# A change to a kernel

A Trainium2 kernel in Tile. Each change is traced through the code before it is run; then its result is given, and at the end why.

## The inputs

From the reference program:

~~~python
D_MODEL = 2048
BATCH = 1
SEQ = 512
DEPTH = 1
DEC_BATCH = 8
DEC_SEQ = 4
PAST_LEN = 2048
PAGE_SIZE = 128
HEAD_DIM = 64
D_CONV = D_MODEL // 2
N_HEADS = (D_MODEL // 2) // HEAD_DIM
D_ATTN = N_HEADS * HEAD_DIM
D_MIX = D_CONV + D_ATTN
CONV_A_WIDTH = 31
DIL_PATTERNS = ((128, 1), (512, 4), (2048, 16))
WIN_MAX = max(w for w, _ in DIL_PATTERNS)
ROPE_THETA = 10000.0
D_FF = 5632
FFN_CONV_WIDTH = 3
EPS = 1e-6
NEG_INF = -1e30
kernel_name = 'hymba_conformer_dilated_convffn_step'
_drawn_inputs = setup_inputs
def setup_inputs(seed: int = 0) -> dict:
    key = jax.random.key(seed)
    ks = jax.random.split(key, 26)
    def nrm(k, shape, s):
        return jax.random.normal(k, shape, jnp.float32) * s
    wb = min(WIN_MAX, PAST_LEN)
    L = DEPTH
    return {
        'x_prompt': nrm(ks[0], (BATCH, SEQ, D_MODEL), 1.0),
        'x_sample': nrm(ks[1], (DEC_BATCH, DEC_SEQ, D_MODEL), 1.0),
        'cache_win_k': nrm(ks[2], (L, DEC_BATCH, wb, N_HEADS, HEAD_DIM), 1.0),
        'cache_win_v': nrm(ks[3], (L, DEC_BATCH, wb, N_HEADS, HEAD_DIM), 1.0),
        'state_conv_a': nrm(ks[4], (L, DEC_BATCH, CONV_A_WIDTH - 1, D_CONV), 0.5),
        'state_ffn_conv': nrm(ks[5], (L, DEC_BATCH, FFN_CONV_WIDTH - 1, 2 * D_FF), 0.5),
        'c_prompt': nrm(ks[6], (BATCH, D_MODEL), 1.0),
        'c_sample': nrm(ks[7], (DEC_BATCH, D_MODEL), 1.0),
        'norm_mix_g': 1.0 + nrm(ks[8], (L, D_MODEL), 0.02),
        'norm_ffn_g': 1.0 + nrm(ks[9], (L, D_MODEL), 0.02),
        'w_ada': nrm(ks[10], (L, D_MODEL, 6 * D_MODEL), 0.5 * D_MODEL ** -0.5),
        'b_ada': nrm(ks[11], (L, 6 * D_MODEL), 0.02),
        'w_in': nrm(ks[12], (L, D_MODEL, 2 * D_CONV + 3 * D_ATTN), D_MODEL ** -0.5),
        'conv_a_w': nrm(ks[13], (L, CONV_A_WIDTH, D_CONV), CONV_A_WIDTH ** -0.5),
        'conv_a_b': nrm(ks[14], (L, D_CONV), 0.02),
        'ln_a_g': 1.0 + nrm(ks[15], (L, D_CONV), 0.02),
        'ln_a_b': nrm(ks[16], (L, D_CONV), 0.02),
        'q_norm_g': 1.0 + nrm(ks[17], (L, HEAD_DIM), 0.02),
        'k_norm_g': 1.0 + nrm(ks[18], (L, HEAD_DIM), 0.02),
        'w_out': nrm(ks[19], (L, D_MIX, D_MODEL), D_MIX ** -0.5),
        'w_up': nrm(ks[20], (L, D_MODEL, 2 * D_FF), D_MODEL ** -0.5),
        'ffn_conv_w': nrm(ks[21], (L, FFN_CONV_WIDTH, 2 * D_FF), FFN_CONV_WIDTH ** -0.5),
        'ffn_conv_b': nrm(ks[22], (L, 2 * D_FF), 0.02),
        'w_down': nrm(ks[23], (L, D_FF, D_MODEL), D_FF ** -0.5),
    }
def setup_inputs(seed=0):
    import zlib
    import numpy as np
    out = dict(_drawn_inputs(seed))
    spreads = {}
    factors = {'norm_mix_g': 2.77,
     'norm_ffn_g': 2.921,
     'conv_a_b': 8.0,
     'ln_a_g': 8.0,
     'ln_a_b': 8.0,
     'q_norm_g': 8.0,
     'k_norm_g': 2.839,
     'ffn_conv_b': 8.0}
    for name, (base, spread) in spreads.items():
        noise = np.random.default_rng([zlib.crc32(name.encode()), seed]).standard_normal(out[name].shape)
        drawn = base * np.exp(spread * noise) if base else spread * noise
        out[name] = __import__('jax').numpy.asarray(drawn.astype(out[name].dtype))
    for name, factor in factors.items():
        out[name] = (out[name] * factor).astype(out[name].dtype)
    return out
~~~

## The kernel

This version passes the check below.

~~~python
from collections import deque
from contextlib import ExitStack
from functools import partial
from itertools import chain
import numpy as np
import concourse.bass as bass
import concourse.tile as tile
from concourse import mybir
F32 = mybir.dt.float32
F32R = mybir.dt.float32r
AF = mybir.ActivationFunctionType
ALU = mybir.AluOpType
AX = mybir.AxisListType
PSUM = bass.MemoryType.PSUM
P = 128
D = 2048
KT = D // P
SEQ = 512
DB = 8
DT = 4
HALF = 272
HP = 256
HS = 16
N_HEADS = 16
HD = 64
NP = N_HEADS // 2
DC = 1024
CT = DC // P
W_CONV = 31
D_FF = 5632
FT = D_FF // P
UT = 2 * FT
PAST = 2048
EPS = 1e-6
NEG = -1e30
PATTERNS = ((128, 1), (512, 4), (2048, 16))
NOLD = 896
NKEY = NOLD + DB * DT
USEG = 2 + SEQ
UW = USEG + DB * (2 + DT)
UN = UW - 2
CHUNK = 4
NCHUNK = FT // CHUNK
RAW_W = 3
RAW_S = 4
W_BUFS = 5
T_BUFS = 4
RATE = 1.85
TAPS = 4
SIDE2 = 4
SIDE3 = 1.4
ADA_STAGES = ([(q, 4 + q) for q in range(4)] + [(8, 9), (10, 11)] +
              [(12 + q, 16 + q) for q in range(4)] + [(20, 21), (22, 23)])
D2D = (PAST - DT) * DC // 8
OFF_IDENT, OFF_ONES, OFF_BLK = 0, 128, 256
OFF_HMASK = 384
C_SMALL = 392
C_ROPE = 2 * 2 * HALF
C_PM = 4 * P
C_SM = NKEY
def sample_positions():
    pos = np.arange(PAST)
    keep = (pos >= PAST - 512) | (pos % 16 < DT)
    return pos[keep]
def log_mult(delta):
    m = np.zeros(delta.shape, np.int64)
    for window, dil in PATTERNS:
        m += (delta >= 0) & (delta <= window) & (delta % dil == 0)
    return np.where(m > 0, 8.0 * np.log(np.maximum(m, 1)), NEG).astype(np.float32)
def token_positions():
    s = np.tile(PAST + np.arange(DT), DB // 2)
    return np.concatenate([np.arange(256), s, np.arange(256, 512), s])
def constants():
    small = np.zeros((P, C_SMALL), np.float32)
    small[:, OFF_IDENT:OFF_IDENT + P] = np.eye(P)
    small[:, OFF_ONES:OFF_ONES + P] = 1.0
    small[:, OFF_BLK:OFF_BLK + P] = np.kron(np.eye(2), np.ones((HD, HD)))
    rows = np.arange(P)
    small[:, OFF_HMASK:OFF_HMASK + 8] = ((rows // DT) % 8)[:, None] == np.arange(8)[None, :]
    half = HD // 2
    inv = np.float32(10000.0) ** (-np.arange(half, dtype=np.float32) / np.float32(half))
    ang = inv.astype(np.float32)[:, None] * token_positions().astype(np.float32)[None, :]
    cos, sin = np.cos(ang).astype(np.float32), np.sin(ang).astype(np.float32)
    rope = np.concatenate([np.tile(cos, (4, 1)), np.tile(np.concatenate([-sin, sin]), (2, 1))], axis=1)
    q = np.arange(P)
    pm = np.concatenate([log_mult(128 * (3 - b) + q[:, None] - q[None, :]) for b in range(4)], axis=1)
    t = rows % DT
    old = log_mult(PAST + t[:, None] - sample_positions()[None, :])
    b = rows // 16
    kb, kt = np.arange(DB * DT) // DT, np.arange(DB * DT) % DT
    new = np.where(b[:, None] == kb[None, :], log_mult(t[:, None] - kt[None, :]), np.float32(NEG))
    sm = np.concatenate([old, new], axis=1)
    return small, rope.astype(np.float32), pm.astype(np.float32), sm.astype(np.float32)
def build(ctx, tc, A):
    nc = tc.nc
    def pool(name, bufs=1, space=None, side=None, to=ctx):
        kw = {"name": name, "bufs": bufs}
        if space is not None:
            kw["space"] = space
        if side is not None:
            kw["side"] = side
        return to.enter_context(tc.tile_pool(**kw))
    pers = pool("pers")
    wp = pool("wp")
    hlp = pool("hlp")
    halfp = pool("halfp", bufs=2)
    ps_main = pool("ps_main", bufs=2, space=PSUM)
    def f32(p, shape, name, **kw):
        return p.tile(shape, F32, name=name, **kw)
    def main_ps():
        return ps_main.tile([P, 2, 512], F32, name="acc")
    def halves(t):
        return t[:, :, 0:HALF]
    def pv(t):
        return t[:, :, 0:HP]
    def sv(t):
        return t[:, :, HP:HALF]
    def sv4(t):
        return t[:, :, HP:HALF].rearrange("p c (b t) -> p c b t", t=DT)
    def strided(view, dims):
        return bass.AP(view.tensor, view.offset, [list(view.ap[0])] + dims)
    def per_batch(ap):
        return ap.rearrange("p (c b o) -> p c b o", c=2, o=1).broadcast_to([P, 2, DB // 2, DT])
    small = f32(pers, [P, C_SMALL], "small")
    nc.scalar.dma_start(small, A["c_small"])
    ident = small[:, OFF_IDENT:OFF_IDENT + P]
    ones = small[:, OFF_ONES:OFF_ONES + P]
    blk = small[:, OFF_BLK:OFF_BLK + P]
    hmask = small[:, OFF_HMASK:OFF_HMASK + 8]
    cin = f32(pers, [P, KT, 9], "cin")
    nc.scalar.dma_start(cin, A["cT"])
    params = f32(pers, [P, 96 + 2 * KT + 2], "params")
    nc.scalar.dma_start(params, A["params"])
    b_ada = params[:, 0:96]
    g_mix = params[:, 96:96 + KT]
    g_ffn = params[:, 96 + KT:96 + 2 * KT]
    cw = f32(pers, [P, CT, W_CONV + 3], "cw")
    nc.scalar.dma_start(cw, A["conv_a"])
    qkg = f32(pers, [P, 4], "qkg")
    nc.scalar.dma_start(qkg, A["qk_g"])
    eps_t = f32(pers, [P, 1], "eps_t")
    nc.vector.memset(eps_t, EPS)
    modT = f32(pers, [P, 96, 9], "modT")
    SH1, SC1, G1, SH2, SC2, G2 = (16 * i for i in range(6))
    silc = cin
    silu_ins = nc.scalar.activation(silc, cin, AF.Silu).ins
    def raw_tile():
        return wp.tile([P, 1024], F32, name="raw_s", bufs=RAW_S)
    def load_w(src):
        raw = wp.tile([P, 1024], F32, name="raw_w", bufs=RAW_W)
        ins = nc.sync.dma_start(raw, src).ins
        return raw.rearrange("p (u a m) -> p u a m", u=2, m=P), ins
    def split_w(r3):
        hi = wp.tile([P, 4, P], F32R, name="whi", bufs=3)
        lo = wp.tile([P, 4, P], F32R, name="wlo", bufs=3)
        split(hi, lo, r3)
        return hi, lo
    def mm3(out, whi, wlo, xhi, xlo, start, stop):
        prods = ((whi, xhi), (whi, xlo), (wlo, xhi))
        for i, (w, x) in enumerate(prods):
            for c in range(2):
                nc.tensor.matmul(out[:, c, 0:HALF], lhsT=w, rhs=x[:, c, :],
                                 start=start and i == 0, stop=stop and i == 2)
    def mm_unit(out, src, xhi, xlo, k0, start, stop):
        raw, ins = load_w(src)
        for u in range(2):
            hi, lo = split_w(raw[:, u])
            for a in range(4):
                k = 4 * u + a
                mm3(out, hi[:, a, :], lo[:, a, :], xhi[:, k0 + k], xlo[:, k0 + k],
                    start and k == 0, stop and k == 7)
        return ins
    def mm_pair_unit(outs, src, xhi, xlo, k0, start, stop):
        raw, _ = load_w(src)
        for u in range(2):
            hi, lo = split_w(raw[:, u])
            for a in range(4):
                k = 2 * u + a // 2
                mm3(outs[a % 2], hi[:, a, :], lo[:, a, :], xhi[:, k0 + k], xlo[:, k0 + k],
                    start and k == 0, stop and k == 3)
    def run(*gens):
        for g in gens:
            for _ in g:
                pass
    background = deque()
    pend = [iter(())]
    def tick(n):
        for _ in range(min(n, len(background))):
            background.popleft()()
    def interleave(main, side, rate, bg):
        due = 0.0
        for n, _ in enumerate(main):
            tick(bg)
            if n % 2:
                next(pend[0], None)
            due += rate
            while due >= 1.0:
                due -= 1.0
                next(side, None)
    def ada_stage(psp, tmp, s):
        ps = psp.tile([P, 512], F32, name="x", bufs=1)
        for kt in range(KT):
            t = raw_tile()
            nc.sync.dma_start(t, A["w_ada"][s, kt])
            for j in range(4):
                nc.tensor.matmul(ps[32 * j:32 * j + 9, 0:256], lhsT=silc[:, kt, :],
                                 rhs=t[:, 256 * j:256 * j + 256], start=kt == 0, stop=kt == KT - 1)
            yield
        st = tmp.tile([P, 256], F32, name="ast", bufs=1)
        nc.gpsimd.memset(st, 0.0)
        for j in range(4):
            nc.scalar.copy(st[32 * j:32 * j + 9, 0:256], ps[32 * j:32 * j + 9, 0:256])
        pt = psp.tile([P, 512], F32, name="m")
        for q in range(2):
            nc.tensor.transpose(pt[:, q * P:(q + 1) * P], st[:, q * P:(q + 1) * P], ident)
        pt_v = pt[:, 0:256].rearrange("p (s j x) -> p j s x", s=2, x=32)
        for u in range(2):
            t0 = 4 * ADA_STAGES[s][u]
            nc.vector.tensor_tensor(
                modT[:, t0:t0 + 4, :].rearrange("p (j s) r -> p j s r", j=2),
                pt_v[:, 2 * u:2 * u + 2, :, 0:9],
                b_ada[:, t0:t0 + 4].rearrange("p (j s o) -> p j s o", j=2, o=1).broadcast_to([P, 2, 2, 9]),
                op=ALU.add)
    def scale_fold(base, gains, k0, n):
        m = modT[:, base + k0:base + k0 + n, :]
        nc.vector.scalar_tensor_tensor(
            m, m, 1.0, gains[:, k0:k0 + n].rearrange("p (k o) -> p k o", o=1).broadcast_to([P, n, 9]),
            op0=ALU.add, op1=ALU.mult)
    def wtile(tmp):
        return tmp.tile([P, 2, HALF], F32, name="w", bufs=W_BUFS)
    def newton(dst, r, v, tmp, add, mul):
        a = wtile(tmp)
        nc.vector.scalar_tensor_tensor(a, v, add, r, op0=ALU.add, op1=ALU.mult)
        nc.vector.scalar_tensor_tensor(a, a, mul, r, op0=ALU.mult, op1=ALU.mult)
        nc.vector.scalar_tensor_tensor(dst, a, 1.5, r, op0=ALU.add, op1=ALU.mult)
    def rstd_from(ps, n, tmp, dst):
        r = wtile(tmp)
        nc.scalar.activation(r, halves(ps), AF.Ln, bias=eps_t[:, 0:1], scale=1.0 / n)
        nc.scalar.activation(r, r, AF.Exp, scale=-0.5)
        newton(dst, r, halves(ps), tmp, n * EPS, -0.5 / n)
    def sumsq(acc, src, tmp, first):
        if first:
            nc.scalar.activation(acc, src, AF.Square)
        else:
            sq = wtile(tmp)
            nc.scalar.activation(sq, src, AF.Square)
            nc.vector.tensor_tensor(acc, acc, sq, op=ALU.add)
    def ones_sum(ps, w, src, start=True, stop=True):
        for c in range(2):
            nc.tensor.matmul(ps[:, c, 0:HALF], lhsT=w, rhs=src[:, c, :], start=start, stop=stop)
    def modulated(xk, rstd, sc, sh, hi, lo, tmp):
        xn = wtile(tmp)
        nc.vector.tensor_tensor(xn, xk, rstd, op=ALU.mult)
        nc.scalar.activation(pv(xn), pv(xn), AF.Identity, bias=modT[:, sh, 0:1], scale=modT[:, sc, 0:1])
        nc.vector.tensor_tensor(sv4(xn), sv4(xn), per_batch(modT[:, sc, 1:9]), op=ALU.mult)
        nc.vector.tensor_tensor(sv4(xn), sv4(xn), per_batch(modT[:, sh, 1:9]), op=ALU.add)
        nc.scalar.copy(hi, xn)
        nc.vector.tensor_tensor(lo, xn, hi.bitcast(F32), op=ALU.subtract)
    def gated_add(dst, ps, gate, tmp):
        nc.vector.scalar_tensor_tensor(pv(dst), pv(ps), modT[:, gate, 0:1], pv(dst),
                                       op0=ALU.mult, op1=ALU.add)
        t = tmp.tile([P, 2, HS], F32, name="tg")
        nc.vector.tensor_tensor(t.rearrange("p c (b t) -> p c b t", t=DT), sv4(ps),
                                per_batch(modT[:, gate, 1:9]), op=ALU.mult)
        nc.vector.tensor_tensor(sv(dst), sv(dst), t, op=ALU.add)
    def split(hi, lo, src):
        nc.scalar.copy(hi, src)
        nc.vector.tensor_tensor(lo, src, hi.bitcast(F32), op=ALU.subtract)
    def hl_tiles():
        return (hlp.tile([P, KT, 2, HALF], F32R, name="hhi"), hlp.tile([P, KT, 2, HALF], F32R, name="hlo"))
    def half_tile():
        return halfp.tile([P, 8, 2, HALF], F32, name="half")
    mid = ctx.enter_context(ExitStack())
    psm = pool("psm", bufs=3, space=PSUM, to=mid)
    with tc.issue_after(silu_ins):
        nc.scalar.preload_act_table_set("natural_log_exp_and_others")
    b1 = mid.enter_context(ExitStack())
    wk = pool("wk", bufs=4, to=b1)
    w_in = A["w_in"]
    rope = f32(wk, [P, 2, 2, HALF], "rope", bufs=1)
    pm = f32(wk, [P, C_PM], "pm", bufs=1)
    mixO = mixA = None
    qs = f32(pers, [P, NP, 2, HS], "qs")
    kn = f32(pers, [P, NP, 2, HS], "kn")
    vn = f32(pers, [P, NP, 2, HS], "vn")
    r1 = mid.enter_context(ExitStack())
    part = f32(pool("partp", to=r1, side="right"), [P, 6, 2, HALF], "part")
    def qkr_tile():
        return wk.tile([P, 2, HALF], F32, name="qkr", bufs=4)
    xh = [half_tile(), half_tile()]
    for i in range(4):
        nc.sync.dma_start(xh[i // 2][:, 4 * (i % 2):4 * (i % 2) + 4], A["xT"][:, 4 * i:4 * i + 4])
    ssum = qkr_tile()
    for k in range(KT):
        sumsq(ssum, xh[k // 8][:, k % 8], wk, k == 0)
    rstd1 = qkr_tile()
    ps = main_ps()
    ones_sum(ps, ones, ssum)
    rstd_from(ps, D, wk, rstd1)
    hhi, hlo = hl_tiles()
    nc.scalar.dma_start(rope, A["c_rope"])
    nc.scalar.dma_start(pm, A["c_pm"])
    for s in range(4):
        run(ada_stage(psm, wk, s))
        scale_fold(SC1, g_mix, 4 * s, 4)
        for k in range(4 * s, 4 * s + 4):
            modulated(xh[k // 8][:, k % 8], rstd1, SC1 + k, SH1 + k, hhi[:, k], hlo[:, k], wk)
        for i in range(3):
            pss = [main_ps(), main_ps()]
            mm_pair_unit(pss, A["w_in0"][i, s], hhi, hlo, 4 * s, True, True)
            for j in range(2):
                dst = part[:, 2 * i + j]
                if s == 0:
                    nc.scalar.copy(dst, halves(pss[j]))
                else:
                    nc.vector.tensor_tensor(dst, halves(pss[j]), dst, op=ALU.add)
    mixO = half_tile()
    def qk_tile(src, n, dst_new, hp):
        sq = wtile(wk)
        nc.scalar.activation(sq, src, AF.Square)
        qg = wtile(wk)
        for s in range(4):
            a, b = 32 * s, 32 * (s ^ 1)
            nc.scalar.copy(qg[a:a + 32], src[b:b + 32])
        r = wtile(wk)
        ss = []
        for c in range(2):
            s_ps = psm.tile([P, 512], F32, name="m")
            nc.tensor.matmul(s_ps[:, 0:HALF], lhsT=blk, rhs=sq[:, c, :], start=True, stop=True)
            nc.scalar.activation(r[:, c], s_ps[:, 0:HALF], AF.Ln, bias=eps_t[:, 0:1], scale=1.0 / HD)
            ss.append(s_ps)
        nc.scalar.activation(r, r, AF.Exp, scale=-0.5)
        for c in range(2):
            nc.vector.scalar_tensor_tensor(sq[:, c], ss[c][:, 0:HALF], HD * EPS, r[:, c], op0=ALU.add, op1=ALU.mult)
        out = qkr_tile()
        nc.vector.scalar_tensor_tensor(out, src, qkg[:, n:n + 1], rope[:, 0], op0=ALU.mult, op1=ALU.mult)
        nc.vector.scalar_tensor_tensor(qg, qg, qkg[:, 2 + n:3 + n], rope[:, 1], op0=ALU.mult, op1=ALU.mult)
        nc.vector.scalar_tensor_tensor(sq, sq, -0.5 / HD, r, op0=ALU.mult, op1=ALU.mult)
        nc.vector.scalar_tensor_tensor(r, sq, 1.5, r, op0=ALU.add, op1=ALU.mult)
        nc.vector.tensor_tensor(out, out, qg, op=ALU.add)
        nc.vector.tensor_tensor(out, out, r, op=ALU.mult)
        nc.gpsimd.tensor_copy(dst_new[:, hp], sv(out))
        return out
    def attn_prompt(hp, qr, kr, vt):
        for qi in range(4):
            n = P * (qi + 1)
            pts = []
            for par in range(2):
                rows = slice(HD * par, HD * par + HD)
                s_ps = psm.tile([P, 512], F32, name="m")
                lq = qr[rows, qi // 2, P * (qi % 2):P * (qi % 2) + P]
                if qi == 3:
                    nc.tensor.matmul(s_ps, lhsT=lq, rhs=kr[rows, :, 0:HP], start=True, stop=True)
                else:
                    n0 = min(n, HP)
                    nc.tensor.matmul(s_ps[:, 0:n0], lhsT=lq, rhs=kr[rows, 0, 0:n0], start=True, stop=True)
                    if qi == 2:
                        nc.tensor.matmul(s_ps[:, HP:n], lhsT=lq, rhs=kr[rows, 1, 0:P], start=True, stop=True)
                p = wk.tile([P, 512], F32, name="t2k", bufs=T_BUFS)
                st = wk.tile([P, 3], F32, name="st", bufs=8)
                nc.vector.tensor_tensor_reduce(p[:, 0:n], s_ps[:, 0:n], pm[:, 512 - n:512], scale=1.0,
                                               scalar=-3.0e38, op0=ALU.add, op1=ALU.max, accum_out=st[:, 0:1])
                nc.vector.tensor_scalar(st[:, 1:2], st[:, 0:1], -0.125, None, op0=ALU.mult)
                nc.scalar.activation(p[:, 0:n], p[:, 0:n], AF.Exp, bias=st[:, 1:2], scale=0.125, accum_out=st[:, 2:3])
                nc.vector.reciprocal(st[:, 0:1], st[:, 2:3])
                nc.vector.tensor_scalar(p[:, 0:n], p[:, 0:n], st[:, 0:1], None, op0=ALU.mult)
                t_ps = psm.tile([P, 512], F32, name="m")
                for kj in range(qi + 1):
                    nc.tensor.transpose(t_ps[:, P * kj:P * kj + P], p[:, P * kj:P * kj + P], ident)
                pt = wk.tile([P, 512], F32, name="t2k", bufs=T_BUFS)
                nc.scalar.copy(pt[:, 0:n], t_ps[:, 0:n])
                pts.append(pt)
            o_ps = psm.tile([P, 512], F32, name="m")
            for kj in range(qi + 1):
                for par in range(2):
                    rows = slice(HD * par, HD * par + HD)
                    nc.tensor.matmul(o_ps[rows, 0:P], lhsT=vt[:, kj, rows],
                                     rhs=pts[par][:, P * kj:P * kj + P], start=kj == 0, stop=kj == qi,
                                     skip_group_check=True)
            nc.scalar.copy(mixO[:, hp, qi // 2, P * (qi % 2):P * (qi % 2) + P], o_ps[:, 0:P])
            yield
    def project(t):
        if t < 6:
            return part[:, t]
        ps = main_ps()
        mm_unit(ps, w_in[t, 0], hhi, hlo, 0, True, False)
        yield
        mm_unit(ps, w_in[t, 1], hhi, hlo, 8, False, True)
        src = wtile(wk)
        nc.scalar.copy(src, halves(ps))
        yield
        return src
    def qkv(hp):
        src = yield from project(3 * hp)
        qr = qk_tile(src, 0, qs, hp)
        src = yield from project(3 * hp + 1)
        kr = qk_tile(src, 1, kn, hp)
        nc.scalar.dma_start(A["o_k_p"][hp], pv(kr))
        vT = yield from project(3 * hp + 2)
        nc.scalar.dma_start(A["o_v_p"][hp], pv(vT))
        nc.gpsimd.tensor_copy(vn[:, hp], sv(vT))
        run(pend[0])
        vt = wk.tile([P, 4, P], F32, name="vt", bufs=1)
        t_ps = psm.tile([P, 512], F32, name="m")
        for kj in range(4):
            nc.tensor.transpose(t_ps[:, P * kj:P * kj + P],
                                vT[:, kj // 2, P * (kj % 2):P * (kj % 2) + P], ident)
        nc.scalar.copy(vt.rearrange("p a b -> p (a b)"), t_ps)
        pend[0] = attn_prompt(hp, qr, kr, vt)
        yield
    def finish_attention():
        yield from pend[0]
    def ada_rest(stages, psp, tmp):
        for s in stages:
            yield from ada_stage(psp, tmp, s)
    def gate_tile(ps_g):
        sig = wtile(wk)
        sig_ins = nc.scalar.activation(sig, halves(ps_g), AF.Sigmoid).ins
        with tc.issue_after(sig_ins):
            nc.scalar.preload_act_table_set("natural_log_exp_and_others")
        return sig
    def conv_tile(i, ps_v, sig):
        g_p = r2p.tile([P, 30 + SEQ], F32, name="g_p", bufs=2)
        g_s = r2p.tile([P, DB, 30 + DT], F32, name="g_s", bufs=2)
        nc.gpsimd.memset(g_p[:, 0:30], 0.0)
        nc.scalar.dma_start(g_s, A["state_a"][i])
        nc.vector.tensor_tensor(g_p[:, 30:].rearrange("p (c n) -> p c n", c=2), pv(ps_v), pv(sig), op=ALU.mult)
        nc.vector.tensor_tensor(g_s.rearrange("p (c b) w -> p c b w", c=2)[:, :, :, 30:],
                                sv4(ps_v), sv4(sig), op=ALU.mult)
        acc = mixA[:, i]
        pa = pv(acc)
        def win(j):
            return g_p[:, j:j + SEQ].rearrange("p (c n) -> p c n", c=2)
        def tap(j):
            nc.vector.scalar_tensor_tensor(pa, win(j), cw[:, i, j:j + 1], pa, op0=ALU.mult, op1=ALU.add)
        def sample(c):
            pr = wk.tile([P, 4, DT, W_CONV + 1], F32, name="t2k", bufs=T_BUFS)
            win_s = strided(g_s[:, 4 * c:4 * c + 4, :], [[30 + DT, 4], [1, DT], [1, W_CONV]])
            taps = cw[:, i, 0:W_CONV].rearrange("p (a o j) -> p a o j", a=1, o=1).broadcast_to([P, 4, DT, W_CONV])
            nc.vector.tensor_tensor(pr[:, :, :, 0:W_CONV], win_s, taps, op=ALU.mult)
            nc.vector.tensor_reduce(sv4(acc)[:, c], pr[:, :, :, 0:W_CONV], axis=AX.X, op=ALU.add)
            if c:
                nc.vector.tensor_scalar(sv(acc), sv(acc), cw[:, i, W_CONV:W_CONV + 1], None, op0=ALU.add)
                nc.scalar.dma_start(A["o_ca_s"][i], g_s)
        nc.scalar.activation(pa, win(0), AF.Identity, bias=cw[:, i, W_CONV:W_CONV + 1], scale=cw[:, i, 0:1])
        nc.scalar.dma_start(A["o_ca_p"][i], g_p[:, SEQ:])
        background.extend(partial(sample, c) for c in range(2))
        background.extend(partial(tap, j) for j in range(1, W_CONV))
    def conv_group(i):
        sig = None
        for t in (1, 0):
            ps = main_ps()
            for h in range(2):
                mm_unit(ps, w_in[24 + 2 * i + t, h], hhi, hlo, 8 * h, h == 0, h == 1)
                if h and t:
                    sig = gate_tile(ps)
                elif h:
                    conv_tile(i, ps, sig)
                yield
    hk = NOLD // 2
    def attn_sample(j):
        vnew = r2p.tile([DB * DT, 2, 256], F32, name="vnew")
        t_ps = psm.tile([P, 512], F32, name="m")
        for n in range(2):
            nc.tensor.transpose(t_ps[0:32, P * n:P * n + P], vn[:, 2 * j + n].rearrange("p c n -> p (c n)"), ident)
        for n in range(2):
            nc.scalar.copy(vnew[:, n], t_ps[0:32, 0:256])
        qb = r2p.tile([P, DB, 2, 32], F32, name="qb")
        nc.gpsimd.memset(qb, 0.0)
        for n in range(2):
            for par in range(2):
                rows = slice(HD * par, HD * par + HD)
                for o in range(2):
                    col = 16 * o + (2 * n + par) * DT
                    nc.gpsimd.tensor_copy(qb.rearrange("p (b o) n x -> p b o n x", o=2)[rows, :, o, n, col:col + DT],
                                          qs[rows, 2 * j + n].rearrange("p c (b o t) -> p (c b) o t", o=2, t=DT)[:, :, o])
        p = r2p.tile([P, NKEY], F32, name="p")
        st = wk.tile([P, 6], F32, name="sst", bufs=2)
        for h in range(2):
            w = hk + 32 * h
            s_ps = psm.tile([P, 512], F32, name="x", bufs=1)
            for o in range(2):
                for n in range(2):
                    ks = []
                    for u in range(2):
                        t = raw_tile()
                        nc.sync.dma_start(t[:, 0:2 * hk], A["kT_c"][j, h, o, n, u])
                        ks += [t[:, 0:hk], t[:, hk:2 * hk]]
                    for g in range(4):
                        nc.tensor.matmul(s_ps[32 * g:32 * g + 32, 0:hk], lhsT=qb[:, 2 * g + o, n, :],
                                         rhs=ks[g], start=o == 0 and n == 0, stop=o == 1 and n == 1,
                                         skip_group_check=True)
                    if h:
                        for g in range(4):
                            nc.tensor.matmul(s_ps[32 * g:32 * g + 32, hk:w], lhsT=qb[:, 2 * g + o, n, :],
                                             rhs=kn[:, 2 * j + n].rearrange("p c n -> p (c n)"),
                                             start=False, stop=o == 1 and n == 1, skip_group_check=True)
                yield
            nc.vector.tensor_tensor_reduce(p[:, h * hk:h * hk + w], s_ps[:, 0:w], smk[:, h * hk:h * hk + w], scale=1.0,
                                           scalar=st[:, 0:1] if h else -3.0e38, op0=ALU.add, op1=ALU.max,
                                           accum_out=st[:, 2 * h:2 * h + 1])
        nc.vector.tensor_scalar(st[:, 3:4], st[:, 2:3], -0.125, None, op0=ALU.mult)
        nc.scalar.activation(p, p, AF.Exp, bias=st[:, 3:4], scale=0.125, accum_out=st[:, 4:5])
        nc.vector.reciprocal(st[:, 5:6], st[:, 4:5])
        nc.vector.tensor_scalar(p, p, st[:, 5:6], None, op0=ALU.mult)
        yield
        o_ps = psm.tile([P, 512], F32, name="x", bufs=1)
        for kt in range(8):
            w = P if kt < 7 else 32
            if kt % 4 == 0:
                t_ps = psm.tile([P, 512], F32, name="m")
                for q in range(4):
                    wq = P if kt + q < 7 else 32
                    nc.tensor.transpose(t_ps[0:wq, P * q:P * q + P], p[:, P * (kt + q):P * (kt + q) + wq], ident)
                pT = wk.tile([P, 512], F32, name="t2k", bufs=T_BUFS)
                if kt == 0:
                    nc.scalar.copy(pT, t_ps)
                else:
                    nc.scalar.copy(pT[:, 0:384], t_ps[:, 0:384])
                    nc.scalar.copy(pT[0:32, 384:512], t_ps[0:32, 384:512])
            rhs = []
            for u in range(2):
                if kt < 7:
                    t = raw_tile()
                    nc.sync.dma_start(t, A["v_c"][j, kt, u])
                    rhs += [t[:, 0:512], t[:, 512:1024]]
                else:
                    rhs += [vnew.rearrange("p a b -> p (a b)")] * 2
            for g in range(4):
                c0 = P * (kt % 4) + 32 * g
                nc.tensor.matmul(o_ps[32 * g:32 * g + 32, :], lhsT=pT[0:w, c0:c0 + 32], rhs=rhs[g],
                                 start=kt == 0, stop=kt == 7)
            yield
        om = wk.tile([P, 8, HD], F32, name="t2k", bufs=T_BUFS)
        nc.vector.tensor_tensor(om, o_ps.rearrange("p (h d) -> p h d", d=HD),
                                hmask.rearrange("p (h o) -> p h o", o=1).broadcast_to([P, 8, HD]), op=ALU.mult)
        od = wk.tile([P, HD], F32, name="t2k", bufs=T_BUFS)
        nc.vector.tensor_reduce(od, om.rearrange("p h d -> p d h"), axis=AX.X, op=ALU.add)
        t_ps = psm.tile([P, 512], F32, name="m")
        nc.tensor.transpose(t_ps[0:HD, 0:P], od, ident)
        src = t_ps[0:HD, 0:P].rearrange("p (c b n r t) -> p c b n r t", c=2, n=2, r=2, t=DT)
        for n in range(2):
            for par in range(2):
                nc.scalar.copy(sv4(mixO[HD * par:HD * par + HD, 2 * j + n]), src[:, :, :, n, par, :])
        yield
    run(qkv(0), qkv(1))
    r1.close()
    mixA = half_tile()
    r2 = mid.enter_context(ExitStack())
    r2p = pool("r2", to=r2, side="right")
    smk = f32(r2p, [P, C_SM], "smk")
    nc.scalar.dma_start(smk, A["c_sm"])
    side = chain(ada_rest(range(4, 6), psm, wk), attn_sample(0), ada_rest(range(6, 8), psm, wk), attn_sample(1),
                 ada_rest(range(8, 10), psm, wk), attn_sample(2))
    seq = [("a", 0), ("h", 2), ("a", 1), ("h", 3), ("a", 2), ("h", 4), ("a", 3), ("h", 5), ("a", 4), ("h", 6),
           ("a", 5), ("a", 6), ("a", 7), ("h", 7)]
    interleave(chain.from_iterable(conv_group(i) if k == "a" else qkv(i) for k, i in seq), side, RATE, TAPS)
    run(side)
    tick(len(background))
    ps = main_ps()
    for i in range(CT):
        ones_sum(ps, ones, mixA[:, i], start=i == 0, stop=i == CT - 1)
    mean = wtile(wk)
    nc.scalar.activation(mean, halves(ps), AF.Copy, scale=-1.0 / DC)
    ps = main_ps()
    for i in range(CT):
        nc.vector.tensor_tensor(mixA[:, i], mixA[:, i], mean, op=ALU.add)
        sq = wtile(wk)
        nc.scalar.activation(sq, mixA[:, i], AF.Square)
        ones_sum(ps, ones, sq, start=i == 0, stop=i == CT - 1)
    rstd = wtile(wk)
    rstd_from(ps, DC, wk, rstd)
    mhi, mlo = hl_tiles()
    for i in range(CT):
        nc.vector.tensor_tensor(mixA[:, i], mixA[:, i], rstd, op=ALU.mult)
        silu_ins = nc.scalar.activation(mixA[:, i], mixA[:, i], AF.Silu, bias=cw[:, i, W_CONV + 2:W_CONV + 3],
                                        scale=cw[:, i, W_CONV + 1:W_CONV + 2]).ins
        split(mhi[:, i], mlo[:, i], mixA[:, i])
    with tc.issue_after(silu_ins):
        nc.scalar.preload_act_table_set("natural_log_exp_and_others")
    x2 = [half_tile()]
    nc.scalar.dma_start(x2[0], A["xT"][:, 0:8])
    def gated(m, ps, tmp):
        gated_add(x2[m // 8][:, m % 8], ps, G1 + m, tmp)
    def first_pair(h, tmp):
        pss = [main_ps(), main_ps()]
        for q in range(2):
            mm_pair_unit(pss, A["w_out0"][2 * h + q], mhi, mlo, 8 * h + 4 * q, q == 0, q == 1)
            yield
        for j in range(2):
            gated(j, pss[j], tmp)
    def conv_half():
        yield from first_pair(0, wk)
        for m in range(2, 8):
            ps = main_ps()
            mm_unit(ps, A["w_out"][m, 0], mhi, mlo, 0, True, True)
            gated(m, ps, wk)
            yield
    side = chain(finish_attention(), attn_sample(3))
    interleave(conv_half(), side, SIDE2, 0)
    run(side)
    scale_fold(SC2, g_ffn, 0, KT)
    nc.scalar.dma_start(A["o_k_n"], kn)
    nc.scalar.dma_start(A["o_v_n"], vn)
    for i in range(CT):
        split(mhi[:, 8 + i], mlo[:, 8 + i], mixO[:, i])
    r2.close()
    b1.close()
    o1 = mid.enter_context(ExitStack())
    op = pool("op", bufs=4, to=o1)
    x2.append(half_tile())
    nc.scalar.dma_start(x2[1], A["xT"][:, 8:16])
    ssum2 = op.tile([P, 2, HALF], F32, name="ssum", bufs=1)
    def rest():
        yield from first_pair(1, op)
        for m in range(2):
            sumsq(ssum2, x2[0][:, m], op, m == 0)
        for m in range(2, KT):
            ps = main_ps()
            for h in range(1 if m < 8 else 0, 2):
                mm_unit(ps, A["w_out"][m, h], mhi, mlo, 8 * h, h == 0 or m < 8, h == 1)
                yield
            gated(m, ps, op)
            sumsq(ssum2, x2[m // 8][:, m % 8], op, False)
    side = ada_rest(range(10, 12), psm, op)
    interleave(rest(), side, SIDE3, 0)
    run(side)
    rstd2 = op.tile([P, 2, HALF], F32, name="rstd", bufs=1)
    ps = main_ps()
    ones_sum(ps, ones, ssum2)
    rstd_from(ps, D, op, rstd2)
    h2hi, h2lo = hl_tiles()
    for k in range(KT):
        modulated(x2[k // 8][:, k % 8], rstd2, SC2 + k, SH2 + k, h2hi[:, k], h2lo[:, k], op)
    mid.close()
    fs = ctx.enter_context(ExitStack())
    psf = pool("psf", bufs=2, space=PSUM, to=fs)
    fp = pool("fp", bufs=1, to=fs)
    fw = f32(fp, [P, UT, 4], "fw")
    nc.scalar.dma_start(fw, A["ffn_conv"])
    copies = [(n, b, i) for n in "kv" for b in range(DB) for i in range(8)]
    turn = [0]
    def ffn_ps():
        turn[0] += 1
        if turn[0] % 2:
            return main_ps()
        return psf.tile([P, 2, 512], F32, name="acc2")
    def shift_cache(ins, n=1):
        for _ in range(n):
            if copies:
                name, b, i = copies.pop(0)
                with tc.issue_after(ins):
                    nc.sync.dma_start(
                        A[f"o_{name}_s"][b, i * D2D:(i + 1) * D2D].rearrange("(p f) -> p f", p=P),
                        A[f"cache_{name}"][b, DT * DC + i * D2D:DT * DC + (i + 1) * D2D].rearrange("(p f) -> p f", p=P))
    def up_conv(m, st_in, tails, slot, ps=None):
        if ps is None:
            ps = ffn_ps()
            for h in range(2):
                ins = mm_unit(ps, A["w_up"][m, h], h2hi, h2lo, 8 * h, h == 0, h == 1)
                if h:
                    shift_cache(ins)
        us = fp.tile([P, UW], F32, name="us", bufs=2)
        seg = us[:, USEG:].rearrange("p (b w) -> p b w", w=2 + DT)
        nc.gpsimd.memset(us[:, 0:2], 0.0)
        nc.gpsimd.tensor_copy(seg[:, :, 0:2], st_in[:, slot])
        nc.scalar.copy(us[:, 2:USEG].rearrange("p (c n) -> p c n", c=2), pv(ps))
        nc.scalar.copy(us[:, USEG:].rearrange("p (c b w) -> p c b w", c=2, w=2 + DT)[:, :, :, 2:], sv4(ps))
        nc.gpsimd.tensor_copy(tails[:, slot, 0, :], us[:, SEQ:SEQ + 2])
        nc.gpsimd.tensor_copy(tails[:, slot, 1:9, :], seg[:, :, DT:DT + 2])
        acc = fp.tile([P, UN], F32, name="ca", bufs=2)
        nc.scalar.activation(acc, us[:, 0:UN], AF.Identity, bias=fw[:, m, 3:4], scale=fw[:, m, 0:1])
        for j in (1, 2):
            nc.vector.scalar_tensor_tensor(acc, us[:, j:j + UN], fw[:, m, j:j + 1], acc, op0=ALU.mult, op1=ALU.add)
        return acc
    acts = {}
    def up_pair(f, st_in, tails, j):
        pss = (None, None)
        if f == 0:
            pss = (ffn_ps(), ffn_ps())
            for q in range(4):
                mm_pair_unit(pss, A["w_up0"][q], h2hi, h2lo, 4 * q, q == 0, q == 3)
        gt = up_conv(f, st_in, tails, 2 * j, pss[0])
        vl = up_conv(FT + f, st_in, tails, 2 * j + 1, pss[1])
        nc.scalar.activation(gt, gt, AF.Silu)
        a = fp.tile([P, 2, HALF], F32, name="a", bufs=1)
        nc.vector.tensor_tensor(pv(a), gt[:, 0:SEQ].rearrange("p (c n) -> p c n", c=2),
                                vl[:, 0:SEQ].rearrange("p (c n) -> p c n", c=2), op=ALU.mult)
        def smp(t):
            return strided(t[:, USEG:UN], [[24, 2], [6, 4], [1, DT]])
        nc.vector.tensor_tensor(sv4(a), smp(gt), smp(vl), op=ALU.mult)
        hi = fp.tile([P, 2, HALF], F32R, name="ahi", bufs=6)
        lo = fp.tile([P, 2, HALF], F32R, name="alo", bufs=6)
        split(hi, lo, a)
        acts[f] = (hi, lo)
    def down(c, last):
        for mp in range(8):
            raw, ins = load_w(A["w_down"][c, mp])
            if mp % 2:
                shift_cache(ins)
            for j in range(2):
                m = 2 * mp + j
                hi, lo = split_w(raw[:, j])
                ps = ffn_ps()
                for k in range(CHUNK):
                    ahi, alo = acts[CHUNK * c + k]
                    mm3(ps, hi[:, k, :], lo[:, k, :], ahi, alo, k == 0, k == CHUNK - 1)
                xm = x2[m // 8][:, m % 8]
                gated_add(xm, ps, G2 + m, fp)
                if last:
                    nc.scalar.dma_start(A["o_y"][m], xm)
    for c in range(NCHUNK):
        st_in = fp.tile([P, 2 * CHUNK, DB, 2], F32, name="st_in", bufs=2)
        nc.scalar.dma_start(st_in, A["state_f"][c])
        tails = fp.tile([P, 2 * CHUNK, 9, 2], F32, name="tails", bufs=2)
        for j in range(CHUNK):
            up_pair(CHUNK * c + j, st_in, tails, j)
            if c and j == 1:
                down(c - 1, False)
        nc.scalar.dma_start(A["o_fc"][c], tails)
    down(NCHUNK - 1, True)
    assert not copies
def tok(xp, xs):
    s = xs.reshape(DB * DT, -1)
    return np.concatenate([xp[0:256], s[0:16], xp[256:512], s[16:32]], axis=0)
def untok(y):
    p = np.concatenate([y[0:256], y[272:528]], axis=0)
    s = np.concatenate([y[256:272], y[528:544]], axis=0)
    return p, s
def chan(a, n):
    return np.asarray(a).reshape(n, P).T
def kernel(**inputs):
    import concourse.bacc as _bacc
    from concourse.bass_utils import run_bass_kernel_spmd as _run
    I = {k: np.asarray(v) for k, v in inputs.items()}
    small, rope, pm, sm = constants()
    def units(w, tiles):
        a = w.reshape(2, 8, P, -1, P)
        a = a.transpose(3, 0, 2, 1, 4)
        return np.ascontiguousarray(a[tiles].reshape(len(tiles), 2, P, 8 * P))
    xT = np.ascontiguousarray(tok(I["x_prompt"][0], I["x_sample"]).T.reshape(KT, P, 2, HALF).transpose(1, 0, 2, 3))
    c9 = np.concatenate([I["c_prompt"], I["c_sample"]], axis=0)
    cT = np.ascontiguousarray(c9.T.reshape(KT, P, 9).transpose(1, 0, 2))
    params = np.concatenate([chan(I["b_ada"][0], 96), chan(I["norm_mix_g"][0], KT), chan(I["norm_ffn_g"][0], KT),
                             np.zeros((P, 2), np.float32)], axis=1)
    conv_a = np.concatenate([I["conv_a_w"][0], I["conv_a_b"], I["ln_a_g"], I["ln_a_b"]], axis=0)
    conv_a = np.ascontiguousarray(conv_a.T.reshape(CT, P, W_CONV + 3).transpose(1, 0, 2))
    ffn_conv = np.concatenate([I["ffn_conv_w"][0], I["ffn_conv_b"]], axis=0)
    ffn_conv = np.ascontiguousarray(ffn_conv.T.reshape(UT, P, 4).transpose(1, 0, 2))
    qk_g = np.stack([np.tile(np.roll(g, s), 2) for s in (0, HD // 2) for g in (I["q_norm_g"][0], I["k_norm_g"][0])],
                    axis=1)
    def pair_units(w, pairs):
        a = w.reshape(4, 4, P, -1, P)[:, :, :, pairs]
        return np.ascontiguousarray(a.transpose(3, 0, 2, 1, 4, 5).reshape(len(pairs), 4, P, 8 * P))
    a_tiles = [t for i in range(CT) for t in (i, CT + i)]
    qkv_tiles = [16 + 8 * n + hp for hp in range(NP) for n in range(3)]
    w_in = units(I["w_in"][0], np.array(qkv_tiles + a_tiles))
    w_in0 = pair_units(I["w_in"][0], np.array(qkv_tiles[:6]).reshape(3, 2))
    w_out0 = pair_units(I["w_out"][0], np.array([[0, 1]]))[0]
    w_up0 = pair_units(I["w_up"][0], np.array([[0, FT]]))[0]
    w_ada = I["w_ada"][0].reshape(KT, P, 24, 512)[:, :, np.array(ADA_STAGES)]
    w_ada = np.ascontiguousarray(w_ada.transpose(2, 0, 1, 3, 4).reshape(len(ADA_STAGES), KT, P, 1024))
    w_out = units(I["w_out"][0], np.arange(16))
    w_up = units(I["w_up"][0], np.arange(UT))
    w_down = I["w_down"][0].reshape(NCHUNK, CHUNK, P, 8, 2, P).transpose(0, 3, 2, 4, 1, 5)
    w_down = np.ascontiguousarray(w_down.reshape(NCHUNK, 8, P, 8 * P))
    sa = I["state_conv_a"][0].transpose(2, 0, 1).reshape(CT, P, DB, 30)
    state_a = np.zeros((CT, P, DB, 30 + DT), np.float32)
    state_a[..., 0:30] = sa
    sf = I["state_ffn_conv"][0].transpose(2, 0, 1).reshape(2, NCHUNK, CHUNK, P, DB, 2)
    state_f = np.ascontiguousarray(sf.transpose(1, 3, 2, 0, 4, 5).reshape(NCHUNK, P, 2 * CHUNK, DB, 2))
    pos = sample_positions()
    kc, vc = I["cache_win_k"][0], I["cache_win_v"][0]
    kT_c = kc[:, pos].transpose(0, 2, 3, 1).reshape(DB, 4, 2, P, 2, NOLD // 2)
    kT_c = kT_c.reshape(2, 2, 2, 4, 2, P, 2, NOLD // 2)
    kT_c = np.ascontiguousarray(kT_c.transpose(3, 6, 2, 4, 0, 5, 1, 7).reshape(4, 2, 2, 2, 2, P, NOLD))
    v_c = vc[:, pos].reshape(2, 4, 7, P, 4, 256)
    v_c = np.ascontiguousarray(v_c.transpose(4, 2, 0, 3, 1, 5).reshape(4, 7, 2, P, 4 * 256))
    arrays = {
        "c_small": small, "c_rope": rope.reshape(P, 2, 2, HALF), "c_pm": pm, "c_sm": sm,
        "xT": xT, "cT": cT, "params": params, "conv_a": conv_a, "ffn_conv": ffn_conv, "qk_g": qk_g,
        "w_ada": w_ada, "w_in": w_in, "w_in0": w_in0, "w_out0": w_out0, "w_up0": w_up0, "w_out": w_out, "w_up": w_up, "w_down": w_down,
        "state_a": state_a, "state_f": state_f, "kT_c": kT_c, "v_c": v_c,
        "cache_k": kc.reshape(DB, PAST * DC), "cache_v": vc.reshape(DB, PAST * DC),
    }
    arrays = {k: np.ascontiguousarray(v) for k, v in arrays.items()}
    outs = {
        "o_y": (KT, P, 2, HALF), "o_k_p": (NP, P, 2, HP), "o_v_p": (NP, P, 2, HP),
        "o_k_n": (P, NP, 2, HS), "o_v_n": (P, NP, 2, HS),
        "o_ca_p": (CT, P, 30), "o_ca_s": (CT, P, DB, 30 + DT),
        "o_fc": (NCHUNK, P, 2 * CHUNK, 9, 2),
        "o_k_s": (DB, (PAST - DT) * DC), "o_v_s": (DB, (PAST - DT) * DC),
    }
    nc = _bacc.Bacc("TRN2", target_bir_lowering=False, num_devices=1)
    aps = {k: nc.dram_tensor(k, a.shape, mybir.dt.from_np(a.dtype), kind="ExternalInput").ap()
           for k, a in arrays.items()}
    for k, s in outs.items():
        aps[k] = nc.dram_tensor(k, s, F32, kind="ExternalOutput").ap()
    with tile.TileContext(nc, schedule_with_timeline_sim=True) as tc, ExitStack() as ctx:
        build(ctx, tc, aps)
    r = _run(nc, [arrays], core_ids=[0]).results[0]
    R = {k: np.asarray(r[k]) for k in outs}
    yp, ys = untok(R["o_y"].reshape(D, 2 * HALF).T)
    def heads(a):
        return np.ascontiguousarray(a.reshape(DC, SEQ).T.reshape(1, 1, SEQ, N_HEADS, HD))
    def new_rows(a):
        return a.reshape(2, HD, NP, DB, DT).transpose(3, 4, 2, 0, 1).reshape(DB, DT, N_HEADS, HD)
    def window(old, new):
        return np.concatenate([old.reshape(DB, PAST - DT, N_HEADS, HD), new_rows(new)], axis=1)[None]
    fc = R["o_fc"].reshape(NCHUNK, P, CHUNK, 2, 9, 2).transpose(4, 5, 3, 0, 2, 1).reshape(9, 2, 2 * D_FF)
    return (
        np.ascontiguousarray(yp)[None], np.ascontiguousarray(ys).reshape(DB, DT, D),
        heads(R["o_k_p"]), heads(R["o_v_p"]),
        np.ascontiguousarray(R["o_ca_p"].reshape(DC, 30).T)[None, None],
        np.ascontiguousarray(fc[0])[None, None],
        window(R["o_k_s"], R["o_k_n"]), window(R["o_v_s"], R["o_v_n"]),
        np.ascontiguousarray(R["o_ca_s"].reshape(DC, DB, 30 + DT)[:, :, DT:].transpose(1, 2, 0))[None],
        np.ascontiguousarray(fc[1:9])[None],
    )
~~~

## The check

Each version is built for the chip and then run in the instruction-level simulator with its race detector on. The run must end, and the outputs must be finite and agree with the reference within bounds. A version can fail by a data race, a semaphore race, a deadlock, NaN or inf, wrong values, a read of memory that it has not written, or a refusal by the build. The simulator fills memory that was never written with NaN and refuses most reads of bytes that still belong to an earlier tile. Tile gives a tile its slot at its first write; tiles of one tag take their slots in the order in which the code first writes them, while other ready work may be reordered; a deadlock over slots is found when the kernel is built.

## Change 1, to the kernel above

~~~diff
--- before.py
+++ after.py
@@ -47,7 +47,9 @@
 T_BUFS = 4
 RATE = 1.85
 TAPS = 4
+TAPS_END = 6
 SIDE2 = 4
+PLAN = "a0 h2 a1 h3 a2 h4 a3 h5 a4 h6 a5 a6 a7"
 SIDE3 = 1.4
 ADA_STAGES = ([(q, 4 + q) for q in range(4)] + [(8, 9), (10, 11)] +
               [(12 + q, 16 + q) for q in range(4)] + [(20, 21), (22, 23)])
@@ -184,6 +186,7 @@
                 pass
     background = deque()
     pend = [iter(())]
+    heads = set()
     def tick(n):
         for _ in range(min(n, len(background))):
             background.popleft()()
@@ -407,6 +410,7 @@
                                 vT[:, kj // 2, P * (kj % 2):P * (kj % 2) + P], ident)
         nc.scalar.copy(vt.rearrange("p a b -> p (a b)"), t_ps)
         pend[0] = attn_prompt(hp, qr, kr, vt)
+        heads.add(hp)
         yield
     def finish_attention():
         yield from pend[0]
@@ -459,6 +463,8 @@
                 yield
     hk = NOLD // 2
     def attn_sample(j):
+        while not {2 * j, 2 * j + 1} <= heads and j < 3:
+            yield
         vnew = r2p.tile([DB * DT, 2, 256], F32, name="vnew")
         t_ps = psm.tile([P, 512], F32, name="m")
         for n in range(2):
@@ -552,10 +558,16 @@
     nc.scalar.dma_start(smk, A["c_sm"])
     side = chain(ada_rest(range(4, 6), psm, wk), attn_sample(0), ada_rest(range(6, 8), psm, wk), attn_sample(1),
                  ada_rest(range(8, 10), psm, wk), attn_sample(2))
-    seq = [("a", 0), ("h", 2), ("a", 1), ("h", 3), ("a", 2), ("h", 4), ("a", 3), ("h", 5), ("a", 4), ("h", 6),
-           ("a", 5), ("a", 6), ("a", 7), ("h", 7)]
-    interleave(chain.from_iterable(conv_group(i) if k == "a" else qkv(i) for k, i in seq), side, RATE, TAPS)
+    interleave(chain.from_iterable(conv_group(int(k[1])) if k[0] == "a" else qkv(int(k[1])) for k in PLAN.split()),
+               side, RATE, TAPS)
     run(side)
+    side = attn_sample(3)
+    for n, _ in enumerate(qkv(7)):
+        tick(TAPS_END)
+        next(pend[0], None)
+        if n > 3:
+            for _ in range(4):
+                next(side)
     tick(len(background))
     ps = main_ps()
     for i in range(CT):
@@ -596,7 +608,7 @@
             mm_unit(ps, A["w_out"][m, 0], mhi, mlo, 0, True, True)
             gated(m, ps, wk)
             yield
-    side = chain(finish_attention(), attn_sample(3))
+    side = chain(finish_attention(), side)
     interleave(conv_half(), side, SIDE2, 0)
     run(side)
     scale_fold(SC2, g_ffn, 0, KT)
~~~

### Trace

1. The hunks, in order.
   - New constants `TAPS_END = 6` and `PLAN`, a string of 13 entries: a0 h2 a1 h3 a2 h4 a3 h5 a4 h6 a5 a6 a7. Entry h7 is not in it.
   - `heads = set()` in `build`: Python bookkeeping only.
   - `heads.add(hp)` at the end of `qkv`, after `pend[0] = attn_prompt(...)`.
   - A `while` guard at the head of `attn_sample`, touching no buffer. Where it yields, it delays the uses behind it, among them those of `vnew`, `qb`, `p`, `sst`, PSUM tags `m` and `x`, and `raw_s`.
   - The interleave now walks `PLAN`; then `run(side)`; then a new loop steps `qkv(7)`, ticking 6 taps, stepping `pend[0]`, and for n > 3 stepping `attn_sample(3)` four times. It touches `qs`, `kn`, `vn`, `mixO`, tags `t2k`, `m`, `x`, `raw_s`.
   - The chain before `conv_half` takes the partly consumed `side`.

2. PLAN parsing. `k[0]` is "a" or "h" and `int(k[1])` is a single digit, 0 to 7. The a-entries cover 0..7 and the h-entries 2..6; heads 0 and 1 come from `run(qkv(0), qkv(1))` and head 7 from the new loop. Every `mixA[:, i]` and every head is still produced once. Closed.

3. Name clash on `heads`. `build` holds a set; the function `heads(a)` is local to `kernel`. The scopes are separate. Closed.

4. Can the guard spin for ever? `while not {2 * j, 2 * j + 1} <= heads and j < 3: yield`. Precedence gives `(not subset) and (j < 3)`. For j=0, heads 0 and 1 are in the set before the interleave. For j=1, heads 2 and 3 come in the second and fourth entries. For j=2, heads 4 and 5 come before h6. When `run(side)` drains the chain, 0..6 are present, so each guard falls through. An empty yield issues no instruction. Closed for j below 3. For j=3 the second conjunct is false, so the guard is skipped at once and nothing in it waits for heads 6 and 7.

5. The yields of `qkv(7)`. Its tiles are `project(21)`, `project(22)`, `project(23)`; all have t >= 6, so the `part` branch is not taken and each yields twice.
   - n=0: after the first `mm_unit` of tile 21.
   - n=1: after the second, and `nc.scalar.copy(src, halves(ps))`.
   - Resume: `qk_tile(src, 0, qs, 7)` writes `qs[:, 7]`; first `mm_unit` of tile 22; n=2.
   - n=3: tile 22 copied.
   - Resume: `qk_tile(src, 1, kn, 7)` writes `kn[:, 7]`; `o_k_p` DMA; first half of tile 23; n=4.
   - n=5: second half of tile 23, copied into its `w` tile.
   - Resume: `o_v_p` DMA, `nc.gpsimd.tensor_copy(vn[:, hp], sv(vT))` writes `vn[:, 7]`, `run(pend[0])`, `vt`, the new `pend[0]`, `heads.add(7)`; n=6.

6. The steps of `attn_sample(3)`. `if n > 3` is true at n=4, 5, 6, so `next(side)` is called 12 times. The generator yields 4 times for scores (h by o), once after softmax, 8 times over kt, and once at the end: 14. Twelve calls raise no StopIteration. The remaining two yields run in the later chain. Closed.

7. Are the operands of those steps written before they are read? The first call comes at n=4.
   - `qs[rows, 2 * j + n]` with j=3 reads heads 6 and 7. `qs[:, 7]` was written before n=2. Closed.
   - `kn[:, 2 * j + n]` at h=1 reads heads 6 and 7. `kn[:, 7]` was written before n=4. Closed.
   - `nc.tensor.transpose(t_ps[0:32, P * n:P * n + P], vn[:, 2 * j + n]...)` reads `vn[:, 6]` and `vn[:, 7]`, and stands near the top of the generator, before its first yield. It is therefore emitted during the first `next(side)`, at n=4.
   - The only writer of `vn[:, 7]` is the `tensor_copy` emitted after the resume from n=5. That is two loop trips later in code order.

8. Could scheduling repair that order? Dependencies are taken from accesses in code order. The read at n=4 has no earlier writer of `vn[:, 7]`; the later copy becomes a write after a read and must wait for the transpose. The order of the fault is thus enforced, not left to chance. `vn` already has writers for heads 0..6, so the tile has its slot and the build has no missing-slot reason to stop.

9. Do those bytes hold anything? `vn` is `f32(pers, [P, NP, 2, HS], "vn")` in a pool with one buffer, entered first and kept to the end. No memset of `vn` is printed and nothing else writes index 7. Per partition, 32 floats (128 bytes) of head 7 are never written at that time. The read is of unwritten memory, which the simulator holds as NaN. The transpose goes through TensorE against the identity, as the Trainium skill's tensor-engine page describes it, so the fill would pass to `t_ps`, which `nc.scalar.copy(vnew[:, n], t_ps[0:32, 0:256])` reads; `vnew` feeds the kt=7 matmul into `o_ps`, and that feeds `mixO` and `o_y`.

10. Before this change, was the same read covered? `attn_sample(3)` was entered from `chain(finish_attention(), attn_sample(3))`, after the whole sequence including ("h", 7), so `vn[:, 7]` was already written. The new loop moves the entry ahead of the write.

11. Remaining places: slots. After 12 calls kt=6 is done; the kt=7 matmuls still hold `o_ps` (tag `x`, one buffer) and the second `pT` (tag `t2k`, four buffers). `finish_attention` then emits more `t2k` tiles first. Does that close a cycle? The kt=7 matmuls need only `pT`, `vnew` and `o_ps`, all existing; they take no new slot and can be moved ahead to release `pT`. No other `x` tile comes before the generator ends: the `ada_rest(range(10, 12), ...)` stages come later. No cycle is seen.

12. Taps. `background` is ticked 6 per trip over 7 trips and then drained by `tick(len(background))` before `mixA` is read. `r2p` closes after `run(side)`, so `vnew`, `qb` and `p` outlive their last use. Closed. No pool grows.

13. Weighing. The build shows no refusal or slot cycle. The one fault found is certain on every schedule: the transpose of `vn[:, 7]` at n=4 precedes its only write after n=5. Its first effect is a read of never-written SBUF; NaN is what this transpose would deliver downstream, so the same fault could also be reported as NaN. Forecast: the run stops on the uninitialised read of `vn` for head 7.

Verdict before the run: it reads memory that it has not written, or goes out of bounds (chance of passing: 3 in 100).

### Result

The version produced NaN or inf.

~~~text
NonfiniteError: m_8502 has 4096 nan elements, 50%
~~~

## Trying a fix

Step 7 found it. The message's 8192 elements fit `t_ps[0:32, 0:256]`, copied to `vnew`; head 7's 32 by 128 half gives the 4096 NaN, 50%. `m_8502` is likely that `t_ps` (name `m`), read by the copy. `vnew` must be built after `vn[:, 7]` is written: kt = 4 falls at n = 6.

~~~diff
--- before.py
+++ after.py
@@ -466,10 +466,4 @@
         while not {2 * j, 2 * j + 1} <= heads and j < 3:
             yield
-        vnew = r2p.tile([DB * DT, 2, 256], F32, name="vnew")
-        t_ps = psm.tile([P, 512], F32, name="m")
-        for n in range(2):
-            nc.tensor.transpose(t_ps[0:32, P * n:P * n + P], vn[:, 2 * j + n].rearrange("p c n -> p (c n)"), ident)
-        for n in range(2):
-            nc.scalar.copy(vnew[:, n], t_ps[0:32, 0:256])
         qb = r2p.tile([P, DB, 2, 32], F32, name="qb")
         nc.gpsimd.memset(qb, 0.0)
@@ -514,4 +508,11 @@
         for kt in range(8):
             w = P if kt < 7 else 32
+            if kt == 4:
+                vnew = r2p.tile([DB * DT, 2, 256], F32, name="vnew")
+                t_ps = psm.tile([P, 512], F32, name="m")
+                for n in range(2):
+                    nc.tensor.transpose(t_ps[0:32, P * n:P * n + P], vn[:, 2 * j + n].rearrange("p c n -> p (c n)"), ident)
+                for n in range(2):
+                    nc.scalar.copy(vnew[:, n], t_ps[0:32, 0:256])
             if kt % 4 == 0:
                 t_ps = psm.tile([P, 512], F32, name="m")
~~~

Four calls at n = 4 give the scores; those at n = 5 reach kt = 2. At n = 6 the tenth call emits kt = 4, after the copy into `vn[:, 7]`. `vnew` is still ready before kt = 7, and its `m` tile stands before `finish_attention`, so the held `pT` waits for no later slot. Tile counts and space stay the same. The remaining risk is a slot cycle over `t2k` or `m` that the NaN did not reveal; it looks small. Chance of passing: 87 in 100.

The patched version passed the check.

The run confirms that with `vnew` built at kt = 4 the NaN is gone and no slot cycle, race or refusal appears; the patched version was not run on a chip. The patch cures the fault and keeps the early start of `attn_sample(3)`. It gives up the early building of `vnew`, in every group j. Raising `n > 3` to `n > 5` would also mend the order, with fewer steps inside `qkv(7)`.

## Why change 1 failed

The rule is that a read must follow its writer in code order. It comes from the way Tile takes dependencies, not from a fact of the chip: a writer emitted later waits behind the read instead of feeding it. A chip would be harmed too: it would use whatever bytes lay there as head 7's new values, giving wrong `o_y` (not run). In the first kernel the same lines ran for j = 3 after `("h", 7)`.

The trace in hindsight. The cause was right, but the predicted form of the failure was not. Step 7 decided it, and step 8 holds with it, as does step 9 up to `t_ps`.

Step 13 forecast that "the run stops on the uninitialised read of `vn` for head 7"; the check reported NaN instead, the alternative that step 13 itself mentioned.

Recounts hold: 7 yields of `qkv(7)`, 12 calls, 14 yields of `attn_sample(3)`. Step 11 rested its finding of no slot cycle on an assumed reordering; the failing version was built and ran as far as the NaN, and the patched version passed, so neither build found a deadlock over slots.

To carry over. When a generator is started earlier, inside another generator's steps, list every buffer read in each of the steps that now run earlier and check that each writer is emitted before the call that emits the read, index by index. Here an unwritten slice, read first by a TensorE transpose, was reported as NaN.
